# A change to a kernel

A Trainium2 kernel in raw Bass. Each change is traced through the code before it is run; then its result is given, and at the end why.

## The inputs

From the reference program:

~~~python
D_MODEL = 2048
BATCH = 1
SEQ = 256
DEPTH = 2
N_A = DEPTH // 2
N_B = DEPTH - N_A
SSM_WIDTH = D_MODEL
SSM_GROUP = 16
SSM_GROUPS = SSM_WIDTH // SSM_GROUP
SSM_STATE = 64
N_HEADS = 16
N_KV = 4
HPG = N_HEADS // N_KV
HEAD_DIM = D_MODEL // N_HEADS
ATT_WIDTH = N_HEADS * HEAD_DIM
N_BRANCH = 3
CMP_LEN = 32
CMP_STRIDE = 16
SEL_LEN = 64
SEL_TOPK = 16
WINDOW = 512
WIN_QBLOCK = 128
SEL_QCHUNK = 32
SEL_BONUS = 1e3
NEG = -1e30
EPS = 1e-6
DEPTH_2 = 1
GDN_HEADS = 8
GDN_HEAD_DIM = 128
GDN_WIDTH = GDN_HEADS * GDN_HEAD_DIM
GDN_CONV = 4
GDN_CHUNK = 64
MOBA_HEADS = 8
MOBA_HEAD_DIM = 128
MOBA_WIDTH = MOBA_HEADS * MOBA_HEAD_DIM
MOBA_BLOCK = 256
MOBA_TOPK = 3
MOBA_Q_CHUNK = 16
REL_BUCKETS = 32
REL_MAX_DIST = 2048
D_FF = ((8 * D_MODEL // 3 + 255) // 256) * 256
PROJ_SPLITS = (GDN_WIDTH,) * 4 + (GDN_HEADS,) * 2 + (MOBA_WIDTH,) * 3 + (D_MODEL,) * 2
D_PROJ = sum(PROJ_SPLITS)
RMS_EPS = 1e-6
NEG_INF = -1e30
_drawn_inputs = setup_inputs
def setup_inputs(seed=0):
    out = dict(first_inputs(seed))
    for name, value in second_inputs(seed + 1).items():
        if name != "x":
            out[name + "_2"] = value
    return out
def setup_inputs(seed=0):
    import zlib
    import numpy as np
    out = dict(_drawn_inputs(seed))
    spreads = {}
    factors = {'norm_g': 8.0,
     'mod_b': 8.0,
     'ssm_lam_re': 8.0,
     'ssm_b_glu': 8.0,
     'kv_norm_g': 8.0,
     'kv_mod_b': 8.0,
     'cmp_pe': 8.0,
     'cmp_b1': 8.0,
     'cmp_b2': 26.499,
     'q_norm_w_2': 6.084,
     'k_norm_w_2': 5.703}
    for name, (base, spread) in spreads.items():
        noise = np.random.default_rng([zlib.crc32(name.encode()), seed]).standard_normal(out[name].shape)
        drawn = base * np.exp(spread * noise) if base else spread * noise
        out[name] = __import__('jax').numpy.asarray(drawn.astype(out[name].dtype))
    for name, factor in factors.items():
        out[name] = (out[name] * factor).astype(out[name].dtype)
    return out
~~~

## The kernel

This version passes the check below. Parts that the changes do not touch are left out, as marked.

~~~python
import math
from contextlib import ExitStack
import numpy as np
import concourse.bass as bass
import concourse.mybir as mybir
F32 = mybir.dt.float32
ALU = mybir.AluOpType
ACT = mybir.ActivationFunctionType
AX_X = mybir.AxisListType.X
ds = bass.ds
P = 128
T = 256
TT = T // P
D = 2048
KD = D // P
QUARTER = KD // 4
RING = 4
# ... lines 18 to 51 left out
ORDER = [("mod0", 16), ("u", 16), ("z", 16), ("glu", 16), ("out", 16), ("kv", 16), ("kvrow", 4),
# ... lines 53 to 57 left out
MIXED = ("u", "z", "glu", "out", "kv", "q")
DENSE = {n: 0 if n == "mod0" else c // 2 if n in MIXED else c for n, c in ORDER}
PBASE = {n: sum(DENSE[m] for m, _ in ORDER[:k]) for k, (n, _) in enumerate(ORDER)}
PAIRS = {"mod0": 0} | {n: 8 + 4 * k for k, n in enumerate(MIXED)}
ROWS = ("mod0", "z")
# ... lines 63 to 75 left out
TURNS = {n: 4 * k for k, n in enumerate(m for m in MIXED if m not in ROWS)}
def build(nc, t):
    ctx = ExitStack()
    with ctx:
        def sb(name, shape):
            return ctx.enter_context(nc.sbuf_tensor(name, shape, F32))
        def sem(name):
            return ctx.enter_context(nc.semaphore(name))
# ... lines 84 to 92 left out
        eps = sb("eps", [P, 1])
        sel = sb("sel", [P, 1])
        w_gate = sb("w_gate", [P, KD, 48])
        w_beta = sb("w_beta", [P, KD, 16])
        cmp_w2 = sb("cmp_w2", [P, 2, P])
        cmp_b2r_all = sb("cmp_b2r", [P, P])
        cmp_b2r = cmp_b2r_all[0:NCMP, :]
        gdn_rows = sb("gdn_rows", [P, 16])
        c_act = sb("c_act", [P, KD])
        mod = sb("mod", [P, 128])
        gain = sb("gain", [P, KD])
        rstd = sb("rstd", [P, T])
        small = sb("small", [P, 328])
        bank = [ctx.enter_context(nc.psum_tensor(f"bank{k}", [P, 512], F32)) for k in range(RING)]
        aux = ctx.enter_context(nc.psum_tensor("aux", [P, 2048], F32))
        def B(k, lo=0, n=4096):
            return arena[:, 4096 * k + lo:4096 * k + lo + n]
        def tiles(ap):
            return ap.rearrange("p (j n) -> p j n", n=T)
        def col(name, lo=0, n=None):
            o, m = COL[name]
            return cols[:, o + lo:o + lo + (m - lo if n is None else n)]
        def cst(name, lo=0, n=None):
            o, m = CON[name]
            return con[:, o + lo:o + lo + (m - lo if n is None else n)]
        ident = cst("ident")
        def A(k, lo=0, n=512):
            return aux[:, 512 * k + lo:512 * k + lo + n]
        def bc(ap, n):
            return ap.rearrange("p (a o) -> p a o", o=1).to_broadcast([ap.shape[0], ap.shape[1], n])
        def rep(ap, n):
            return ap.rearrange("p (o a) -> p o a", o=1).to_broadcast([ap.shape[0], n, ap.shape[1]])
        SH0, SC0, GT0, KSH, KSC, SH1, SC1, GT1 = (mod[:, 16 * k:16 * k + 16] for k in range(8))
        cols_in = sem("cols_in")
        x_in = sem("x_in")
        x_again = sem("x_again")
        params_in = sem("params_in")
        weights_in = [sem(f"weights_in{k}") for k in range(RING)]
        products = sem("products")
        slot_free = [sem(f"slot_free{k}") for k in range(RING)]
        acc_ready = sem("acc_ready")
        acc_used = sem("acc_used")
        c_ready = sem("c_ready")
        sel_ready = sem("sel_ready")
        rows_ready_m = sem("rows_ready_m")
        cols_ready = sem("cols_ready")
        summed = sem("summed")
        sq_ready = sem("sq_ready")
        ms_ready = sem("ms_ready")
        std_ready = sem("std_ready")
        h_ready = sem("h_ready")
        h_scaled = sem("h_scaled")
        h_shared = sem("h_shared")
        x_ready = sem("x_ready")
        stored = sem("stored")
        def wait_free(eng, n, r):
            eng.wait_ge(slot_free[n % RING], r + n // RING + 1)
        def wait_landed(eng, n, r):
            eng.wait_ge(weights_in[n % RING], 16 * r + 16 * (n // RING + 1))
        def load(sp, n, r, src):
            dst, from_ = src
            wait_free(sp, n, r)
            sp.dma_start(dst(ring[:, n % RING, :]), from_).then_inc(weights_in[n % RING], 16)
        def stream(sp, name, src):
            steps(sp, name, lambda i, k: load(sp, BASE[name] + k, i, src(i, k)), COUNT[name])
        def stream_mod0(sp, src):
            steps(sp, "mod0", lambda i, k: load(sp, BASE["mod0"] + k, i, src(i, k)), 12)
            for k in range(4):
                if k == 2:
                    load(sp, *place("u", 0, 0), tiles_of("u")(0, 0))
                load(sp, k, 3, src(3, k))
        def stream_mixed(sp, name, src, mod_src):
            def turn(i):
                def rows(p):
                    for x, (n, r) in enumerate(mod_slots(name, i, p)):
                        load(sp, n, r, mod_src(i, 2 * PAIRS[name] + 2 * p + x))
                for p in range(2):
                    for k in (2 * p, 2 * p + 1):
                        n, r = place(name, i, k)
                        if name != "u" or (i, k) != (0, 0):
# ... lines 173 to 179 stand in the diff
                    turn(i)
            else:
                with sp.Fori(0, COUNT[name] // 8) as i:
                    turn(i)
        def tiles_of(name, count=SLOT):
            view = t["t_" + name]
            def src(i, k):
                from_ = view[k:k + 1] if isinstance(i, int) and i == 0 else view[ds(4 * i + k, 1)]
                return (lambda slot: slot[:, 0:count]), from_.rearrange("o p n -> (o p) n")
            return src
        def steps(eng, name, body, count=None):
            count = DENSE[name] if count is None else count
            if count // 4 > 1:
                with eng.Fori(0, count // 4) as i:
                    for k in range(4):
                        body(i, k)
            else:
                for k in range(count - count % 4):
                    body(0, k)
            for k in range(count - count % 4, count):
                body(0, k)
        def place(name, i, k):
            step = 1 if name == "u" else 3
            return (BASE[name] + 4 * (k // 2) + step * (k % 2), 2 * i) if name in MIXED else (BASE[name] + k, i)
        def mod_slots(name, i, k):
            return [(BASE[name] + 4 * k + (2 - x if name == "q" else 2 + x if name == "u" else 1 + x), 2 * i) for x in range(2)]
        def slot_ready(pe, name, i, k):
            n, r = place(name, i, k)
            wait_landed(pe, n, r)
            wait_free(pe, n, r)
            return n % RING
        def dense(pe, name, act, kd=KD, ready=None, turned=None, begin=0):
            def body(i, k):
                s = slot_ready(pe, name, i, k)
                w = ring[:, s, :].rearrange("p (j n) -> p j n", n=SLOT_COLS)
                first = ready is not None and (i, k) == (0, begin)
                parts = range(0, kd, ready[0]) if first else (0,)
                for at in parts:
                    if first:
                        for sem_, before in ready[1]:
                            pe.wait_ge(sem_, before + at // ready[0] + 1)
                    for f in range(2):
                        for j in range(at, at + ready[0] if first else kd):
                            last = nc.tensor.matmul(bank[s][:, T * f:T * f + T], w[:, j, P * f:P * f + P], act[:, j, :],
                                                    start=f == 0 and j == 0, stop=f == 1 and j == kd - 1)
                last.then_inc(products, 1)
            if name not in TURNS:
                steps(pe, name, body)
                return
            pairs = DENSE[name] // 2
            for m in range(begin, DENSE[name]):
                body(m // 4, m % 4)
                if m == begin and turned:
# ... lines 233 to 239 stand in the diff
            for f in range(2):
                for j in range(KD):
                    if ready and f == 0 and j % QUARTER == 0:
                        pe.wait_ge(ready[0], ready[1] + j // QUARTER + 1)
                    last = nc.tensor.matmul(bank[s][:, T * f:T * f + T], w[:, j, P * f:P * f + P], act[:, j, :],
                                            start=j == 0, stop=j == KD - 1)
            last.then_inc(products, 1)
        def dense_piece(s, act, first, count):
            w = ring[:, s, :].rearrange("p (j n) -> p j n", n=SLOT_COLS)
            for m in range(first, first + count):
                f, j = m // KD, m % KD
                last = nc.tensor.matmul(bank[s][:, T * f:T * f + T], w[:, j, P * f:P * f + P], act[:, j, :],
                                        start=j == 0, stop=j == KD - 1)
            if first + count == 2 * KD:
                last.then_inc(products, 1)
# ... lines 255 to 260 stand in the diff
                for f in range(TT):
                    for j in range(KD):
                        last = nc.tensor.matmul(bank[s][:, T * f:T * f + T], act[:, j, P * f:P * f + P], w[:, j, :],
                                                start=j == 0, stop=j == KD - 1)
                last.then_inc(products, 1)
            steps(pe, name, body)
# ... lines 267 to 275 stand in the diff
            for n, r in slots:
                wait_landed(dve, n, r)
            s0, s1 = (n % RING for n, _ in slots)
            for j in range(KD):
                at = slice(SLOT_COLS * j, SLOT_COLS * j + SLOT_COLS)
                w, a = ring[:, s0:s1 + 1:s1 - s0, at], acc[:, k % 2]
                if j == 0:
                    nc.vector.tensor_scalar(a, w, c_act[:, j:j + 1], None, ALU.mult)
                else:
                    nc.vector.scalar_tensor_tensor(a, w, c_act[:, j:j + 1], a, ALU.mult, ALU.add)
                if j < KD - 1:
                    dve.drain()
            dve.drain().then_inc(acc_ready, 1)
            for s in (s0, s1):
                nc.vector.nop().then_inc(slot_free[s], 1)
        def mod_columns(pe, name, i, k):
            pe.wait_ge(acc_ready, 2 * i + TURNS[name] + k + 1)
            pair = 2 * i + k
            for q in range(4):
                last = nc.tensor.matmul(MOD_SUMS[name][32 * q:32 * q + 32, :], lone[:, 3 - pair:35 - pair],
                                        ACC[name][:, k, q // 2, P * (q % 2):P * (q % 2) + P], start=pair == 0, stop=pair == 3)
            last.then_inc(acc_used, 1)
        def act_mod_kept(act, name):
            act.wait_ge(acc_used, TURNS[name] + 6)
            nc.scalar.copy(MOD_KEPT, MOD_SUMS[name]).then_inc(cols_kept, 1)
        def pe_mod_turned(pe, name):
            pe.wait_ge(cols_kept, TURNS[name] // 4 + 1)
            picked = ident.rearrange("p (q r) -> p r q", r=32)[:, 0:4, :]
            nc.tensor.matmul(MOD_COLS[name].rearrange("p (r q) -> p r q", q=4), MOD_KEPT, picked,
                             start=True, stop=True).then_inc(cols_turned, 1)
        def dve_mods(dve, name):
            with dve.Fori(0, 2) as i:
                for k in range(2):
                    mod_pair(dve, name, i, k)
        def dve_mod_bias(dve, name):
            dve.wait_ge(cols_turned, TURNS[name] // 4 + 1)
            at = 4 * PAIRS[name]
            nc.vector.tensor_tensor(mod[:, at:at + 16], MOD_COLS[name], col("mod_b", at, 16), ALU.add)
            dve.drain()
        def mod_rows(n, out):
            w = ring[:, n % RING, :].rearrange("p (j n) -> p j n", n=SLOT_COLS)
            for a in range(KD // 4):
                for q in range(4):
                    j = 4 * a + q
                    last = nc.tensor.matmul(out[32 * q:32 * q + 32, :], c_act[:, j:j + 1].to_broadcast([P, 32]), w[:, j, :],
                                            start=a == 0, stop=a == KD // 4 - 1)
            last.then_inc(rows_ready_m, 1)
        def mod_row_columns(stage, dst):
            for f in range(2):
                last = nc.tensor.matmul(dst[:, f:f + 1], stage[:, P * f:P * f + P], sel[:], start=True, stop=True)
            last.then_inc(cols_ready, 1)
        def product_ready(act, name, i, k):
            act.wait_ge(products, 4 * i + PBASE[name] + k + 1)
            act.wait_ge(params_in, 16 * N_PARAMS)
            n, r = place(name, i, k)
            return n % RING
        def loop_wait(act, sem, value):
            act.wait_ge(sem, value)
            act.wait_ge(params_in, 16 * N_PARAMS)
        def drain_to(act, name, dst, func=ACT.Copy, scale=1.0):
            def body(i, k):
                s = product_ready(act, name, i, k)
                at = slice(2 * k, 2 * k + 2) if isinstance(i, int) else ds(8 * i + 2 * k, 2)
                nc.scalar.activation(dst[:, at, :], bank[s][:].rearrange("p (f n) -> p f n", f=2), func,
                                     scale=scale).then_inc(slot_free[s], 1)
            steps(act, name, body)
        def wait_drained(eng, name):
            n = BASE[name] + COUNT[name] - 1
            eng.wait_ge(slot_free[n % RING], n // RING + 2)
        SQUARES = {"out": (1, B(1), None), "o": (9, B(0), B(3)), "out2": (17, B(1), None)}
        def act_mean_square(act, sq):
            act.wait_ge(x_ready, 1)
            nc.scalar.activation(sq, xT[:].rearrange("p j n -> p (j n)"), ACT.Square).then_inc(sq_ready, 1)
            act_root(act, 0)
        def act_root(act, k):
            act.wait_ge(ms_ready, k + 1)
            nc.scalar.activation(rstd[:], A(0, 0, T), ACT.Sqrt, scale=1.0 / D, bias=eps[:]).then_inc(std_ready, 1)
        def pe_mean_square(pe, sq):
            pe.wait_ge(sq_ready, 1)
            for j in range(KD):
# ... lines 356 to 376 left out
        AHEAD_OUT = [bank[BASE["kv"] % RING][:, 0:T + 1], bank[2][:, 0:T + 1]]
        def pe_kv_first(pe):
            s = slot_ready(pe, "kv", 0, 0)
# ... lines 380 to 391 left out
        def dve_kv_first(dve):
            v = nc.vector
            dve.wait_ge(products, PBASE["kv"] + 1)
# ... lines 395 to 397 left out
            dve.drain().then_inc(slot_free[BASE["kv"] % RING], 1)
            for f in range(2):
                v.tensor_scalar(tiles(B(4))[:, f, :], tiles(B(4))[:, f, :], small[:, f:f + 1], None, ALU.add)
        def act_residual(act, name, dst, k):
            first, sq, sq_gain = SQUARES[name]
            o = COL["final_g"][0]
            def body(i, k):
                s = product_ready(act, name, i, k)
                at = ds(8 * i + 2 * k, 2)
                to, from_ = dst[:, at, :], bank[s][:].rearrange("p (f n) -> p f n", f=2)
                if name == "out":
                    to = to.rearrange("p f (c s) -> p f s c", s=2)
                    from_ = bank[s][:].rearrange("p (f s c) -> p f s c", f=2, s=2)
# ... lines 411 to 547 left out
        def dve_residual(dve, name, out, gate):
            for m in range(DENSE[name]):
                if m % 2 == 0:
                    mod_pair(dve, name, m // 4, m % 4 // 2)
                if m == 0:
                    dve_mod_bias(dve, "glu")
# ... lines 554 to 587 left out
        def late_bank(n):
            return bank[2 * (n % 2)], bank[2 * (n % 2) + 1]
# ... lines 590 to 797 left out
        def pe_mod0(pe):
# ... lines 799 to 810 left out
            for n in range(FIRST_MODS):
                if n > 1:
                    wait_free(pe, n + RING - 2, 0)
                rows(n, bank[n % 2])
# ... lines 815 to 821 left out
            rows(FIRST_MODS, bank[1])
            pe_u_first(pe, range(2, 3))
            columns(FIRST_MODS)
            rows(FIRST_MODS + 1, bank[1])
# ... lines 826 to 830 left out
        def pe_u_first(pe, quarters_):
# ... lines 832 to 835 left out
            for q in quarters_:
                pe.wait_ge(h_ready, q + 1)
                pe.wait_ge(h_shared, q + 1)
                for f in range(2):
                    for j in range(QUARTER * q, QUARTER * q + QUARTER):
                        last = nc.tensor.matmul(bank[s][:, T * f:T * f + T], w[:, j, P * f:P * f + P], hT[:, j, :],
# ... lines 842 to 844 left out
        def act_mod0(act):
            for n in range(COUNT["mod0"]):
# ... lines 847 to 851 left out
                nc.scalar.copy(ROW_STAGE[n % 2], bank[n % 2 if n < FIRST_MODS else 1][:, 0:SLOT_COLS]).then_inc(slot_free[n % RING], 1)
# ... lines 853 to 881 left out
        def act_modulated(act, dst, shift, before, quarters_=range(4)):
# ... lines 883 to 1029 left out
        def pe_transposed(pe, b):
# ... lines 1031 to 1034 left out
            for m in range(4):
                last = nc.tensor.transpose(bank[2 + b % 2][:, P * m:P * m + P], BB[m][:, at], ident)
# ... lines 1037 to 1044 left out
        def act_transposed(act, b):
            act.wait_ge(bT_ready, b + 1)
            nc.scalar.copy(BT[:, b, :], bank[2 + b % 2][:]).then_inc(bT_kept, 1)
# ... lines 1048 to 1058 left out
            even = cst("iota").rearrange("p (c s) -> p s c", s=2)[:, 0, :]
            for k in range(4):
                last = nc.scalar.activation(PH[:, P * k:P * k + P], even, ACT.Copy, scale=turns[:, 4 * b + k:4 * b + k + 1])
            last.then_inc(turns_ready, 1)
        def act_trig(act, b):
            act.wait_ge(frac_ready, b + 1)
            if b > 1:
                act.wait_ge(turned, b - 1)
                act.wait_ge(z_sined, b - 1)
            nc.scalar.activation(NSIN[b % 2], PH, ACT.Sin, scale=-TURN)
            nc.scalar.activation(COS[b % 2], PH, ACT.Sin, scale=TURN / 2)
            act.drain()
            nc.scalar.activation(COS[b % 2], COS[b % 2], ACT.Square)
            act.drain()
            nc.scalar.activation(COS[b % 2], COS[b % 2], ACT.Copy, scale=-2.0, bias=1.0).then_inc(trig_ready, 1)
            if b + 1 < SBLOCKS:
                act_turns(b + 1)
        def z_place(b):
            m = b // 2
            i, k = m // 4, m % 4
            n, r = place("z", i, k)
            return i, k, n, m, *row_place(m)
        z_rows = bank[1][:]
        def row_place(m):
            return BASE["z"] + 4 * (m % 4 // 2) + 1 + m % 2, 2 * (m // 4)
        def act_ssm(act):
            def z_copy(b):
                i, k, n, m, row, turn = z_place(b)
                s = product_ready(act, "z", i, k)
                nc.scalar.copy(z_all[:, 2 * m:2 * m + 2, :],
                               bank[s][:].rearrange("p (f n) -> p f n", f=2)).then_inc(slot_free[s], 1)
            def finish(b):
                act.wait_ge(ysum_ready, b + 1)
                nc.scalar.activation(u_all[:, b, :], u_all[:, b, :], ACT.Gelu_apprx_tanh).then_inc(y_kept, 1)
            act_mod_kept(act, "u")
            for b in range(SBLOCKS):
                if b + 1 < SBLOCKS:
                    act_trig(act, b + 1)
                if b:
                    finish(b - 1)
                if b % 2 == 0 and b:
                    z_copy(b - 1)
                if b % 2:
                    i, k, n, m, row, turn = z_place(b)
                    act.wait_ge(rows_ready_m, COUNT["mod0"] + m + 1)
                    act.wait_ge(cols_ready, COUNT["mod0"] + m)
                    nc.scalar.copy(rstd[:], z_rows[:, 0:SLOT_COLS]).then_inc(slot_free[row % RING], 1)
            z_copy(SBLOCKS - 1)
            finish(SBLOCKS - 1)
            act.drain()
            nc.scalar.activation(B(1), B(1), ACT.Silu).then_inc(z_kept, 1)
        def pe_ssm(pe):
            def inputs(b):
                pe.wait_ge(bu_used, b + 1)
                for r in range(2):
                    for s in range(2):
                        for k in range(4):
                            rows = slice(32 * k, 32 * k + 32)
                            at = P * (2 * s + r)
                            last = nc.tensor.matmul(A(k, P * r, P), BT[rows, b, at:at + P], u_all[rows, b, P * s:P * s + P],
                                                    start=s == 0, stop=s == 1)
                last.then_inc(bu_ready, 1)
            def outputs(b):
                pe.wait_ge(summed, b + 1)
                if b:
                    pe.wait_ge(ysum_ready, b)
                y = bank[2][:, 0:T]
                z = planes(ZC)
                for k in range(4):
                    rows = slice(32 * k, 32 * k + 32)
                    nc.tensor.matmul(y[rows, 0:P], K0[rows, 32 * b:32 * b + 32], u_all[rows, b, 0:P], start=True, stop=False)
                for r, c in enumerate((CA_RE, CA_IM)):
                    for k in range(4):
                        rows, at = slice(32 * k, 32 * k + 32), 32 * (4 * b + k)
                        nc.tensor.matmul(y[rows, 1:P], c[:, at:at + 32], z[:, k, r, 0:P - 1], start=False, stop=r == 1)
                for r, c in enumerate((C_RE, C_IM)):
                    for k in range(4):
                        rows, at = slice(32 * k, 32 * k + 32), 32 * (4 * b + k)
                        last = nc.tensor.matmul(y[rows, P:2 * P], c[:, at:at + 32], z[:, k, r, :], start=r == 0, stop=r == 1)
                last.then_inc(y_ready, 1)
# ... lines 1139 to 1144 stand in the diff
                    inputs(b + 1)
                i, k, n, m, row, turn = z_place(b)
                if b % 2 == 0:
# ... lines 1148 to 1154 stand in the diff
                        wait_free(pe, old + RING, old_turn)
                        mod_row_columns(rstd[:], z_rows[:, 272 + 2 * m - 2:272 + 2 * m])
                    wait_landed(pe, row, turn)
                    wait_free(pe, row, turn)
                    mod_rows(row, z_rows[:, 0:SLOT_COLS])
            outputs(SBLOCKS - 1)
            wait_free(pe, row + RING, turn)
            mod_row_columns(rstd[:], z_rows[:, 272 + 14:272 + 16])
        def dve_rounded(dve, b):
            dve.wait_ge(turns_ready, b + 1)
            nc.vector.tensor_scalar(ROUNDED, PH, ROUND, ROUND, ALU.add, ALU.subtract)
        def dve_fraction(dve):
            dve.drain()
            nc.vector.tensor_tensor(PH, PH, ROUNDED, ALU.subtract).then_inc(frac_ready, 1)
        def dve_turns(dve, b):
            dve_rounded(dve, b)
            dve_fraction(dve)
        def dve_ssm(dve):
            v = nc.vector
            def finish(b):
                dve.wait_ge(y_ready, b + 1)
                v.scalar_tensor_tensor(u_all[:, b, :], u_all[:, b, :], col("ssm_d", b, 1), bank[2][:, 0:T],
                                       ALU.mult, ALU.add).then_inc(ysum_ready, 1)
            def turned_sum(b):
                dve.wait_ge(z_sined, b + 1)
                v.tensor_tensor(ZC, ZC, ZS, ALU.add)
                dve.drain().then_inc(summed, 1)
            v.nop().then_inc(bu_used, 1)
            dve_turns(dve, 1)
            for b in range(SBLOCKS):
                z, ms, zc = planes(Z[b % 2]), planes(MS), planes(ZC)
                w = aux[:].rearrange("p (k x n) -> p k x n", k=4, x=4)[:, :, 0:2, :]
                co, si = COS[b % 2], NSIN[b % 2]
                dve.wait_ge(trig_ready, b + 1)
                dve.wait_ge(bu_ready, b + 1)
                dve.drain()
                v.tensor_tensor(ms, w, both(si), ALU.mult)
                if b > 1:
                    dve.wait_ge(z_sined, b - 1)
                v.tensor_tensor(z, w, both(co), ALU.mult).then_inc(bu_used, 1)
                dve.drain()
                v.tensor_tensor(z[:, :, 0, :], z[:, :, 0, :], ms[:, :, 1, :], ALU.subtract)
                v.tensor_tensor(z[:, :, 1, :], z[:, :, 1, :], ms[:, :, 0, :], ALU.add)
                if b:
                    turned_sum(b - 1)
                else:
                    dve.drain()
                for k in range(4):
                    m = mag2[:, 4 * b + k:4 * b + k + 1].to_broadcast([P, P])
                    for r in range(2):
                        v.tensor_tensor_scan(z[:, k, r, :], m, z[:, k, r, :], 0.0, ALU.mult, ALU.add)
                if b + 2 < SBLOCKS:
                    dve_rounded(dve, b + 2)
                if b:
                    finish(b - 1)
                if b + 2 < SBLOCKS:
                    dve_fraction(dve)
                else:
                    dve.drain()
                co3 = co.rearrange("p (k n) -> p k n", k=4)
                v.tensor_tensor(zc[:, :, 0, :], z[:, :, 0, :], co3, ALU.mult)
                v.scalar_tensor_tensor(zc[:, :, 1, :], z[:, :, 1, :], -1.0, co3, ALU.mult, ALU.mult)
                dve.drain().then_inc(turned, 1)
            turned_sum(SBLOCKS - 1)
            finish(SBLOCKS - 1)
        def dve_z_bias(dve):
            dve.wait_ge(cols_ready, COUNT["mod0"] + 8)
            at = 4 * PAIRS["z"]
            nc.vector.tensor_tensor(mod[:, at:at + 16], z_rows[:, 272:288], col("mod_b", at, 16), ALU.add)
            dve.drain()
        def pool_ssm(pool):
            g = nc.gpsimd
            for b in range(SBLOCKS):
                pool.wait_ge(turned, b + 1)
                z, zs, si = planes(Z[b % 2]), planes(ZS), NSIN[b % 2].rearrange("p (k n) -> p k n", k=4)
                for r in range(2):
                    g.tensor_tensor(zs[:, :, 1 - r, :], z[:, :, r, :], si, ALU.mult)
                pool.drain().then_inc(z_sined, 1)
        def act_glu(act):
            s_all = tiles(B(2))
            def body(i, k):
                s = product_ready(act, "glu", i, k)
                for f in range(2):
                    at = 2 * k + f
                    o = COL["b_glu"][0] + at
                    last = nc.scalar.activation(s_all[:, ds(8 * i + at, 1), :].rearrange("p a n -> p (a n)"),
                                                bank[s][:, T * f:T * f + T], ACT.Sigmoid,
                                                bias=cols[:, ds(8 * i + o, 1)])
                last.then_inc(slot_free[s], 1)
            steps(act, "glu", body)
            act_mod_kept(act, "glu")
        def dve_glu(dve):
            for s in range(DENSE["glu"]):
# ... lines 1248 to 1250 left out
                if s % 2 == 0:
                    mod_pair(dve, "glu", s // 4, s // 2 % 2)
                if s == 0:
                    dve.wait_ge(yz_ready, 1)
                n, r = place("glu", s // 4, s % 4)
# ... lines 1256 to 1299 left out
        def dve_norm1(dve):
# ... lines 1301 to 1304 left out
            dve_mods(dve, "kv")
            dve_mod_bias(dve, "out")
            dve_mod_bias(dve, "kv")
            dve_modulated(dve, hT[:], col("norm_g", 16, 16), SC1, SH1)
        def act_kv(act):
            for m in range(1, DENSE["kv"]):
                s = product_ready(act, "kv", m // 4, m % 4)
                nc.scalar.copy(tiles(B(4))[:, 2 * m:2 * m + 2, :],
                               bank[s][:].rearrange("p (f n) -> p f n", f=2)).then_inc(slot_free[s], 1)
            act_mod_kept(act, "kv")
            def body(i, k):
                s = product_ready(act, "kvrow", i, k)
                nc.scalar.copy(v_row[:, k // 2, :, SLOT_COLS * (k % 2):SLOT_COLS * (k % 2) + SLOT_COLS],
                               bank[s][:].rearrange("p (t n) -> p t n", t=TT)).then_inc(slot_free[s], 1)
            steps(act, "kvrow", body)
        def dve_cmp_in(dve):
            wait_drained(dve, "kv")
# ... lines 1322 to 1327 left out
        def pe_cmp(pe):
            pe.wait_ge(cmp_ready, 1)
            for k in range(2):
                s = slot_ready(pe, "cmp", 0, k)
                for l in range(CMP_LEN):
                    x = cmp_in[k][l // 16].rearrange("p (h a l) -> p h a l", h=KV, l=16)
                    x = x[:, :, l // 16:l // 16 + NCMP, l % 16]
                    last = nc.tensor.matmul(bank[s][:, 0:60].rearrange("p (h a) -> p h a", h=KV),
# ... lines 1336 to 1343 left out
        def act_cmp(act):
            for k in range(2):
                s = product_ready(act, "cmp", 0, k)
                nc.scalar.activation(hid[:, k, :], bank[s][:, 0:60], ACT.Gelu_apprx_tanh,
# ... lines 1348 to 2144 left out
        cols_kept = sem("cols_kept")
        qkb_ready = sem("qkb_ready")
        cols_turned = sem("cols_turned")
# ... lines 2148 to 2357 left out
        def pe_products(n, pair, half, x, halves, begins=True, ends=True):
            w, (s1, s2, s3, s4), (x1, x2, x3, x4) = weights(n, half), sums(n, half), halves
            first, second = bank[2 * pair], bank[2 * pair + 1]
# ... lines 2361 to 2369 left out
        def pe_ffn(pe):
            for n in range(PLAIN):
# ... lines 2372 to 2374 left out
                last = pe_behind("out2", w, bank[2 * n]) if n else pe_ahead(pe, "out2", w, bank[2 * n])
# ... lines 2376 to 2395 left out
        def act_keep(act, pair, firsts, done):
            loop_wait(act, f_first, firsts)
            nc.scalar.copy(f_keep[pair][:, 0:P], bank[2 * pair][:, 0:P]).then_inc(f_kept, 1)
            loop_wait(act, f_done, done)
            nc.scalar.copy(f_keep[pair][:, P:2 * P], bank[2 * pair + 1][:, 0:P]).then_inc(f_kept, 1)
# ... lines 2401 to 2434 left out
        def dve_joined(dve, pair, dst, kept):
            v = nc.vector
            c1, c5 = f_keep[pair][:, 0:P], f_keep[pair][:, P:2 * P]
            first, second = bank[2 * pair], bank[2 * pair + 1]
# ... lines 2439 to 2462 left out
        def dve_ffn(dve):
# ... lines 2464 to 2468 left out
            nc.vector.tensor_tensor(hid_tiles[:, 0:2, :], bank[0][:].rearrange("p (f n) -> p f n", f=2), rep(rstd[:], 2), ALU.mult)
# ... lines 2470 to 2472 left out
            nc.vector.tensor_tensor(f_up.rearrange("p (f n) -> p f n", f=2), bank[2][:].rearrange("p (f n) -> p f n", f=2),
# ... lines 2474 to 2499 left out
        def _(sp):
# ... lines 2501 to 2503 left out
            for name in ("u", "z", "glu"):
# ... lines 2505 to 2507 left out
            for name in ("out", "kv"):
# ... lines 2509 to 2535 left out
        def _(pe):
# ... lines 2537 to 2541 left out
            dense(pe, "glu", u_all)
            dense(pe, "out", tiles(B(2)), ready=(2, ((glu_ready, 0),)), turned="glu")
            pe_kv_first(pe)
            dense(pe, "kv", tiles(B(0)), ready=(QUARTER, ((h_ready, 4), (h_shared, 4))), turned="out", begin=1)
# ... lines 2546 to 2549 left out
            pe_mod_turned(pe, "q")
# ... lines 2551 to 2761 left out
def ring_tiles(x, w_qg, w_in, kv):
# ... lines 2763 to 2768 left out
    return {
        "mod": cut(np.concatenate([x["mod_w"][0], x["kv_mod_w"], x["mod_w"][1]], 1)),
        "u": cut(x["ssm_w_in"][0][:, 0:D]), "z": cut(x["ssm_w_in"][0][:, D:2 * D]),
        "glu": cut(x["ssm_w_glu"][0]), "out": cut(x["ssm_w_out"][0]),
        "kv": cut(kv[:, 0:D]), "kvrow": part(kv, D, "kvrow"),
# ... lines 2774 to 2783 left out
def lay_out(x):
# ... lines 2785 to 2802 left out
    kv = x["w_kv"].reshape(D, 6, 512)[:, [0, 1, 2, 4, 3, 5]].reshape(D, 3072)
# ... lines 2804 to 2818 left out
    out |= {"t_" + n: w for n, w in ring_tiles(x, w_qg, w_in, kv).items()}
# ... lines 2820 to 2835 left out
~~~

## The check

Each version is built for the chip and then run in the instruction-level simulator with its race detector on. The run must end, and the outputs must be finite and agree with the reference within bounds. A version can fail by a data race, a semaphore race, a deadlock, NaN or inf, wrong values, a read of memory that it has not written, or a refusal by the build. The simulator fills memory that was never written with NaN and refuses most reads of bytes that still belong to an earlier tile.

## Change 1, to the kernel above

~~~diff
--- before.py
+++ after.py
@@ -173,7 +173,7 @@
                             load(sp, n, r, src(i, k))
                         if name == "u" and (i, k) == (0, 1):
                             sp_params(sp)
-                        if k % 2 == (1 if name == "u" or name == "kv" and (i, p) != (0, 0) else 0):
+                        if k % 2 == (1 if name in ("u", "kv") and (name == "u") == ((i, p) == (0, 0)) else 0):
                             rows(p)
             if name in ("u", "kv"):
                 for i in range(COUNT[name] // 8):
@@ -233,7 +233,8 @@
                     pe_mod_turned(pe, turned)
                 if m % 2 == 0 and m:
                     mod_columns(pe, name, (m // 2 - 1) // 2, (m // 2 - 1) % 2)
-            mod_columns(pe, name, (pairs - 1) // 2, (pairs - 1) % 2)
+            if name not in ("u", "kv"):
+                mod_columns(pe, name, (pairs - 1) // 2, (pairs - 1) % 2)
         def dense_slot(pe, name, i, k, act, ready=None):
             s = slot_ready(pe, name, i, k)
             w = ring[:, s, :].rearrange("p (j n) -> p j n", n=SLOT_COLS)
@@ -255,6 +256,8 @@
         def dense_rows(pe, name, act):
             def body(i, k):
                 if k == 1:
+                    mod_columns(pe, "kv", 1, 1)
+                if k == 2:
                     pe_mod_turned(pe, "kv")
                 s = slot_ready(pe, name, i, k)
                 w = ring[:, s, :].rearrange("p (j n) -> p j n", n=SLOT_COLS)
@@ -267,9 +270,9 @@
         ACC = {n: (B(1, 0, 1024) if n == "q" else E[:, 0:1024] if n == "u" else E[:, 1024:2048])
                .rearrange("p (b x n) -> p b x n", b=2, x=2) for n in TURNS}
         lone = cst("causal", 32, 35)
-        MOD_SUMS = {n: bank[{"q": 0, "u": 3}.get(n, 1)][:, 0:P] for n in TURNS}
+        MOD_SUMS = {n: bank[{"q": 0, "u": 3, "kv": 2}.get(n, 1)][:, 0:P] for n in TURNS}
         MOD_KEPT = small[:, 200:328]
-        MOD_COLS = {"u": bank[1][:, 256:272], "glu": A(3, 0, 16), "out": A(2, 0, 16), "kv": A(3, 0, 16), "q": A(2, 0, 16)}
+        MOD_COLS = {"u": bank[2][:, 256:272], "glu": A(3, 0, 16), "out": A(2, 0, 16), "kv": A(3, 0, 16), "q": A(2, 0, 16)}
         def mod_pair(dve, name, i, k):
             slots, acc = mod_slots(name, i, k), ACC[name]
             dve.wait_ge(acc_used, 2 * i + TURNS[name] + k + 1)
@@ -1139,6 +1142,8 @@
             wait_drained(pe, "u")
             inputs(0)
             for b in range(SBLOCKS):
+                if b == 1:
+                    pe_mod_turned(pe, "u")
                 if b:
                     outputs(b - 1)
                 if b + 1 < SBLOCKS:
@@ -1148,7 +1153,7 @@
                     slot_ready(pe, "z", i, k)
                 dense_piece(n % RING, hT, KD * (b % 2), KD)
                 if b == 0:
-                    pe_mod_turned(pe, "u")
+                    mod_columns(pe, "u", 1, 1)
                 if b % 2 == 0:
                     if m:
                         old, old_turn = row_place(m - 1)
~~~

### Trace

1. Hunks, in order.
   - H1 (`stream_mixed`): for u, the two mod rows load after the second dense tile only at (i, p) = (0, 0), and otherwise after the first. Touches ring slots 0-3, `weights_in`, `slot_free`.
   - H2 (`dense`): the last `mod_columns` (pair 3) is dropped for u and kv.
   - H3 (`dense_rows`): at k == 1 it runs `mod_columns(pe, "kv", 1, 1)`; `pe_mod_turned(pe, "kv")` moves from k == 1 to k == 2.
   - H4: `MOD_SUMS["kv"]` moves from bank 1 to bank 2, columns 0:128. `MOD_COLS["u"]` moves from bank 1 to bank 2, columns 256:272.
   - H5 (`pe_ssm`): `pe_mod_turned(pe, "u")` moves to the start of b == 1.
   - H6 (`pe_ssm`): `mod_columns(pe, "u", 1, 1)` stands after the first `dense_piece`.

2. H1, kv. For kv the new test gives 1 when (i, p) != (0, 0), else 0. That is the old value. Names outside u and kv give 0, as before.

3. H1, u. Dense tiles use `place` with step 1: slots 0 and 1. Rows use slots 2 and 3.
   - Trip (0,0): dense 0 is already loaded, then dense 1, then rows.
   - Trip (0,1): slot 0 (dense m=2), slots 2 and 3, slot 1 (m=3).
   - Last trip, (1,1): m=6, rows, m=7.
   
   Could SP block on a row slot while the DVE needs the tile behind it? Rows of pair j wait for `slot_free[2]` and `[3]`, raised by `mod_pair` j-1. That waits for `acc_used` >= j. With two starting credits (the total of 6 in `act_mod_kept` is 2+4), this needs `mod_columns` of pair j-3, issued after body 2j-4. That body's tile loads before pair j. For j=3 it is body 2, loaded in trip (0,1). No cycle in the printed lines. Slot numbers and turns are the same per tile, so every `weights_in` threshold still names the same load.

4. H2 and H6 counts. PE columns for u: after m=2 pair 0, after m=4 pair 1, after m=6 pair 2, and now pair 3 in `pe_ssm`. Its wait is `acc_ready` >= 2+0+1+1 = 4, the fourth DVE pair. `start=pair == 0` is false and `stop` is true. DVE pair 3 needs `acc_used` >= 4, given by pair 1's columns. Glu is later on the PE queue. Each u pair is still issued once.

5. Does ACT block forever? `act_ssm` opens with `act_mod_kept(act, "u")`, waiting for `acc_used` >= 6, now met only inside b = 0. Before it PE needs:
   - `wait_drained(pe, "u")`: n=31, slot 3, `slot_free[3]` >= 9, raised by DVE pair 3.
   - `inputs(0)`: `bu_used` >= 1, the DVE nop.
   - `inputs(1)`: `bu_used` >= 2, raised in DVE b=0 after `dve_turns(dve, 1)`, `trig_ready` >= 1 and `bu_ready` >= 1.
   
   Turns for block 1 come from the tail of `act_trig(act, 0)`, and `act_ssm` itself begins with `act_trig(act, b + 1)`, so block 0 precedes it. Z tile slot 0 needs u's m=6 drained, also ACT work before `act_ssm`. PE reaches the columns without anything from `act_ssm`. At b=1 `pe_mod_turned` wants `cols_kept` >= 1, which ACT gives next. No cycle.

6. Bank 3 holds the u sums longer. Within b=0, `inputs` writes aux and `dense_piece` writes bank 0. Z's first use of bank 3 is m=1 at b=2. Its `slot_ready` wants `slot_free[3]` >= 9, already met, and the landed tile, so it does not cover ACT's read of the sums. The turned call at b=1 waits for `cols_kept`, and PE is in order, so b=2 comes after the read. Closed by `pe.wait_ge(cols_kept, TURNS[name] // 4 + 1)`.

7. Could transposes in `bank[2 + b % 2]` fall between pairs 2 and 3? A whole-bank transpose after u's dense part would have destroyed the finished sums before `act_ssm` copied them in the passing version too, so they come earlier. A start matmul at other columns of bank 3 would clear the bits there, which the Trainium skill's PSUM page says turns the next add into an overwrite. No printed line does so; the calls in 2537 to 2541 are left out.

8. The accumulator bytes of u pair 3, `E[:, 512:1024]`, are now read after `inputs(1)`. DVE may by then be in block 0, updating `Z[0]`, and the read has no order against those writes. Does E overlap them? Placement of E and the planes is in left-out lines, so no overlap is shown. This is the riskiest spot of the u move.

9. `MOD_COLS["u"]` in bank 2. The turned matmul at b=1 precedes `outputs(0)`, so no DVE `finish` is reading bank 2. Y occupies columns 0:256; 256:272 is disjoint. A later `start=True` of `outputs` clears bits and leaves the data. The old place in bank 1 would share a bank with `z_rows`, which ACT copies at b=1; the new one avoids that. `dve_mod_bias(dve, "u")` is outside `dve_ssm`. It must follow it: even the old turned call came after `inputs(1)`, which needs DVE block 0. The u columns are `mod[:, 32:48]`, which is GT0, due for the residual. `AHEAD_OUT[1]` rewrites column 256 after the out product, and out's tiles pass through the residual stage first. The exact call site is left out.

10. The kv sums in bank 2. `AHEAD_OUT[1]` is `bank[2][:, 0:T + 1]`, used by kv's first tile. Pair 0 of kv's columns writes bank 2 after body m=2. That body is n=BASE+4, slot 0 again, and its `wait_free` needs the `slot_free` increment from `dve.drain().then_inc(slot_free[BASE["kv"] % RING], 1)` in `dve_kv_first`. What follows that drain in the function works in SBUF. Later kv dense tiles use banks 0 and 3. The race closes on that drain.

11. Kvrow. k=0 uses slot and bank 0, then columns pair 3 waits for `acc_ready` >= 2+12+1+1 = 16 and raises `acc_used` to 18, which `act_mod_kept(act, "kv")` wants (12+6). PE needs no kvrow drain first. k=1 writes bank 1, no longer the home of kv's sums. At k=2 the turned call waits for `cols_kept` >= 4, after ACT's read of bank 2, and only then does k=2 overwrite bank 2. `DENSE["kvrow"]` is 4, so `steps` unrolls and k is a Python integer. `dve_mod_bias(dve, "kv")` waits one PE body longer; k=1's tile needs only SP and DVE pair 3, both earlier.

12. Operands stay legal: fp32 PSUM outputs inside one bank, no new SBUF, and both names are defined before the build calls use them.

13. Weighing: every printed dependency closes. The riskiest new access is bank 2 for the kv sums, held by the `slot_free` increment after `dve_kv_first` and by `cols_kept` before kvrow k=2. The remaining doubt is the unseen placement of E and unseen matmuls in bank 3. A pass is the forecast; if it fails, a data race on E is likeliest.

Verdict before the run: it passes the check (chance of passing: 77 in 100).

### Result

The version passed the check.

## Why change 1 passed

A near version failed with a data race:

~~~text
PsumBankConflict: PSUM bank conflict (core 0): PE WRITE(bank1) and the earlier Activation READ(bank1) both use PSUM bank 1, partitions 0-31, and nothing orders them: the earlier instruction is Activation instruction #86 and engine PE is only synchronized with Activation instructions through #76.
Prior Instruction I-10961 : ACT TensorCopy wait:S[cols_ready]>=16 out=[dt.float32@rstd_set:[[256, 128], [1, 256]]] in=[dt.float32@bank1_set:[[512, 128], [1, 256]]]  update:S[slot_free1]++1
[cut]
~~~

From that version to this one:

~~~diff
--- before.py
+++ after.py
@@ -273,5 +273,5 @@
         MOD_SUMS = {n: bank[{"q": 0, "u": 3, "kv": 2}.get(n, 1)][:, 0:P] for n in TURNS}
         MOD_KEPT = small[:, 200:328]
-        MOD_COLS = {"u": bank[1][:, 256:272], "glu": A(3, 0, 16), "out": A(2, 0, 16), "kv": A(3, 0, 16), "q": A(2, 0, 16)}
+        MOD_COLS = {"u": bank[2][:, 256:272], "glu": A(3, 0, 16), "out": A(2, 0, 16), "kv": A(3, 0, 16), "q": A(2, 0, 16)}
         def mod_pair(dve, name, i, k):
             slots, acc = mod_slots(name, i, k), ACC[name]
@@ -1143,4 +1143,6 @@
             inputs(0)
             for b in range(SBLOCKS):
+                if b == 1:
+                    pe_mod_turned(pe, "u")
                 if b:
                     outputs(b - 1)
@@ -1153,6 +1155,4 @@
                 if b == 0:
                     mod_columns(pe, "u", 1, 1)
-                if b == 1:
-                    pe_mod_turned(pe, "u")
                 if b % 2 == 0:
                     if m:
~~~

The easiest place to break was u's turned matmul. It follows `mod_rows(row, z_rows[:, 0:SLOT_COLS])` of b = 0, after which ACT copies `z_rows`, bank 1, into `rstd`. The near version kept `MOD_COLS["u"]` at `bank[1][:, 256:272]` and called `pe_mod_turned(pe, "u")` in b == 1 after the dense piece.

Its message shows that pair: a PE write of bank 1 against the ACT copy that waits `S[cols_ready]>=16`, the m = 0 copy. PE knows ACT only through #76; the read is #86. By the printed order, #76 is likely the last activation of `act_turns` for block 2, whose `turns_ready` the DVE waits for before it signals PE. The copy that raises `cols_kept` is earlier still, before both `act_trig` calls, so `pe.wait_ge(cols_kept, ...)` cannot cover the read. Columns 256:272 against 0:256 do not help. The deciding rule comes from the message, and the Trainium skill's PSUM page agrees: two engines may not use one bank × quadrant unordered.

The passing version writes `bank[2][:, 256:272]`, before `outputs(0)` writes bank 2 and before any `finish` reads it; y fills columns 0:256, so the result survives. In the kernel before the change, the turned call stood in b == 0 ahead of `mod_rows`, and ACT's copy waits for `rows_ready_m` from those later rows. In this version the bank change removes this pair.

On a chip. No chip run of this version is shown, and a pass in the simulator leaves that open.

The trace in hindsight. The forecast was right. Step 9 decided it: bank 1 "would share a bank with `z_rows`, which ACT copies at b=1", exactly the near version's conflict, though step 13 ranked the kv sums as riskier.

Step 5 is false in "`act_ssm` itself begins with `act_trig(act, b + 1)`": it begins with `act_mod_kept(act, "u")`, as the same step says earlier. Its conclusion stands.

Recounted and right: `slot_free[3]` >= 9, `acc_ready` >= 4 and 16, `acc_used` 6 and 18, `cols_kept` >= 4.

Steps 7, 8, 9 and 10 rested partly on left-out lines: bank 3 users, placement of E, the `dve_mod_bias(dve, "u")` call, and the readers of `AHEAD_OUT`. The pass settles these for the simulator.

To carry over. When a PSUM-writing matmul is moved past another that fills the same bank for a different engine, check that its wait covers that engine's later read of the bank, not merely an earlier one; disjoint columns do not help.
